# A change to a kernel

A Trainium2 kernel in raw Bass. Each change is traced through the code before it is run; then its result is given, and at the end why.

## The reference

~~~python
import jax, jax.numpy as jnp
from jax import lax
import numpy as np
D_MODEL = 1024
BATCH = 1
SEQ = 256
DEPTH = 2
N_MEM = 256
POOL_WINDOWS = (2, 4, 8, 16)
N_POOL_GROUPS = 4
POOL_WIDTH = D_MODEL // 2
POOL_GROUP = POOL_WIDTH // N_POOL_GROUPS
CONV_WIDTH = D_MODEL // 2
CONV_K = 3
N_XHEADS = 4
XHEAD_DIM = D_MODEL // N_XHEADS
D_FF = 2816
N_EXPERTS = 8
TOP_K = 2
D_FF_EXPERT = 3584
EPS = 1e-6
N_DENSE = (DEPTH + 1) // 2
N_MOE = DEPTH // 2
IN_WIDTH = POOL_WIDTH + 3 * CONV_WIDTH + 2 * D_MODEL
kernel_name = "hybrid_pool_shortconv_xattn_moe"
def rmsnorm(x, g):
    xf = x.astype(jnp.float32)
    y = xf * lax.rsqrt(jnp.mean(xf * xf, axis=-1, keepdims=True) + EPS)
    return (y * g.astype(jnp.float32)).astype(x.dtype)
def pool_mixer(u, w_group, scale):
    s = u.shape[1]
    uf = u.astype(jnp.float32)
    pos1 = jnp.arange(1, s + 1, dtype=jnp.float32)[None, :, None]
    outs = []
    for g, w in enumerate(POOL_WINDOWS):
        ug = uf[..., g * POOL_GROUP:(g + 1) * POOL_GROUP]
        cs = jnp.cumsum(ug, axis=1)
        lag = jnp.pad(cs, ((0, 0), (w, 0), (0, 0)))[:, :s]
        mean = (cs - lag) / jnp.minimum(pos1, float(w))
        outs.append(mean - ug)
    p = jnp.stack(outs, axis=2).astype(u.dtype)
    y = jnp.einsum('bsgc,gcd->bsgd', p, w_group)
    return y.reshape(u.shape) * scale
def short_conv(z, conv_w):
    s = z.shape[1]
    zp = jnp.pad(z, ((0, 0), (CONV_K - 1, 0), (0, 0)))
    y = conv_w[0] * zp[:, 0:s]
    for k in range(1, CONV_K):
        y = y + conv_w[k] * zp[:, k:k + s]
    return y
def cross_attention(h, mem_n, wq, wk, wv, wo):
    b, s, _ = h.shape
    m = mem_n.shape[1]
    q = (h @ wq).reshape(b, s, N_XHEADS, XHEAD_DIM)
    k = (mem_n @ wk).reshape(b, m, N_XHEADS, XHEAD_DIM)
    v = (mem_n @ wv).reshape(b, m, N_XHEADS, XHEAD_DIM)
    sc = jnp.einsum('bshd,bmhd->bhsm', q, k).astype(jnp.float32) * (XHEAD_DIM ** -0.5)
    p = jax.nn.softmax(sc, axis=-1).astype(v.dtype)
    o = jnp.einsum('bhsm,bmhd->bshd', p, v).reshape(b, s, D_MODEL)
    return o @ wo
def swiglu(h, wg, wu, wd):
    return (jax.nn.silu(h @ wg) * (h @ wu)) @ wd
def moe_ffn(h, w_router, wg, wu, wd):
    b, s, d = h.shape
    hf = h.reshape(b * s, d)
    logits = (hf @ w_router).astype(jnp.float32)
    topv, topi = lax.top_k(logits, TOP_K)
    wts = jax.nn.softmax(topv, axis=-1)
    gate = jnp.sum(jax.nn.one_hot(topi, N_EXPERTS, dtype=jnp.float32) * wts[..., None], axis=1)
    out = jnp.zeros_like(hf)
    for e in range(N_EXPERTS):
        out = out + gate[:, e:e + 1].astype(hf.dtype) * swiglu(hf, wg[e], wu[e], wd[e])
    return out.reshape(b, s, d)
def setup_inputs(seed: int = 0) -> dict:
    key = jax.random.key(seed)
    ks = jax.random.split(key, 32)
    f32 = jnp.float32
    def nrm(k, shape, fan_in):
        return jax.random.normal(k, shape, f32) * (fan_in ** -0.5)
    def gain(k, shape):
        return 1.0 + 0.05 * jax.random.normal(k, shape, f32)
    return {
        "x": jax.random.normal(ks[0], (BATCH, SEQ, D_MODEL), f32),
        "mem": jax.random.normal(ks[1], (BATCH, N_MEM, D_MODEL), f32),
        "g_mix": gain(ks[2], (DEPTH, D_MODEL)),
        "w_in": nrm(ks[3], (DEPTH, D_MODEL, IN_WIDTH), D_MODEL),
        "w_pool_group": nrm(ks[4], (DEPTH, N_POOL_GROUPS, POOL_GROUP, POOL_GROUP), POOL_GROUP),
        "pool_scale": gain(ks[5], (DEPTH, POOL_WIDTH)),
        "w_pool_out": nrm(ks[6], (DEPTH, POOL_WIDTH, D_MODEL), POOL_WIDTH),
        "conv_w": nrm(ks[7], (DEPTH, CONV_K, CONV_WIDTH), CONV_K),
        "w_conv_out": nrm(ks[8], (DEPTH, CONV_WIDTH, D_MODEL), CONV_WIDTH),
        "w_mix_out": nrm(ks[9], (DEPTH, D_MODEL, D_MODEL), D_MODEL),
        "g_xattn": gain(ks[10], (DEPTH, D_MODEL)),
        "g_mem": gain(ks[11], (DEPTH, D_MODEL)),
        "w_xq": nrm(ks[12], (DEPTH, D_MODEL, D_MODEL), D_MODEL),
        "w_xk": nrm(ks[13], (DEPTH, D_MODEL, D_MODEL), D_MODEL),
        "w_xv": nrm(ks[14], (DEPTH, D_MODEL, D_MODEL), D_MODEL),
        "w_xo": nrm(ks[15], (DEPTH, D_MODEL, D_MODEL), D_MODEL),
        "g_ffn": gain(ks[16], (DEPTH, D_MODEL)),
        "w_ff_gate": nrm(ks[17], (N_DENSE, D_MODEL, D_FF), D_MODEL),
        "w_ff_up": nrm(ks[18], (N_DENSE, D_MODEL, D_FF), D_MODEL),
        "w_ff_down": nrm(ks[19], (N_DENSE, D_FF, D_MODEL), D_FF),
        "w_router": nrm(ks[20], (N_MOE, D_MODEL, N_EXPERTS), D_MODEL),
        "w_e_gate": nrm(ks[21], (N_MOE, N_EXPERTS, D_MODEL, D_FF_EXPERT), D_MODEL),
        "w_e_up": nrm(ks[22], (N_MOE, N_EXPERTS, D_MODEL, D_FF_EXPERT), D_MODEL),
        "w_e_down": nrm(ks[23], (N_MOE, N_EXPERTS, D_FF_EXPERT, D_MODEL), D_FF_EXPERT),
        "g_final": gain(ks[24], (D_MODEL,)),
    }
def reference(x, mem, g_mix, w_in, w_pool_group, pool_scale, w_pool_out, conv_w, w_conv_out, w_mix_out,
              g_xattn, g_mem, w_xq, w_xk, w_xv, w_xo, g_ffn, w_ff_gate, w_ff_up, w_ff_down,
              w_router, w_e_gate, w_e_up, w_e_down, g_final):
    o_c = POOL_WIDTH
    o_b = o_c + CONV_WIDTH
    o_u = o_b + CONV_WIDTH
    o_g = o_u + CONV_WIDTH
    for l in range(DEPTH):
        h = rmsnorm(x, g_mix[l])
        z = h @ w_in[l]
        u_pool = z[..., :o_c]
        c_gate = z[..., o_c:o_b]
        b_gate = z[..., o_b:o_u]
        u_conv = z[..., o_u:o_g]
        gates = jax.nn.sigmoid(z[..., o_g:].astype(jnp.float32)).astype(x.dtype)
        y_pool = pool_mixer(u_pool, w_pool_group[l], pool_scale[l]) @ w_pool_out[l]
        y_conv = (b_gate * short_conv(c_gate * u_conv, conv_w[l])) @ w_conv_out[l]
        merged = gates[..., :D_MODEL] * y_pool + gates[..., D_MODEL:] * y_conv
        x = x + merged @ w_mix_out[l]
        h = rmsnorm(x, g_xattn[l])
        mem_n = rmsnorm(mem, g_mem[l])
        x = x + cross_attention(h, mem_n, w_xq[l], w_xk[l], w_xv[l], w_xo[l])
        h = rmsnorm(x, g_ffn[l])
        if l % 2 == 0:
            i = l // 2
            x = x + swiglu(h, w_ff_gate[i], w_ff_up[i], w_ff_down[i])
        else:
            i = l // 2
            x = x + moe_ffn(h, w_router[i], w_e_gate[i], w_e_up[i], w_e_down[i])
    return rmsnorm(x, g_final)
_drawn_inputs = setup_inputs
def setup_inputs(seed=0):
    import zlib
    import numpy as np
    out = dict(_drawn_inputs(seed))
    spreads = {}
    factors = {'g_xattn': 3.273, 'g_mem': 2.887}
    for name, (base, spread) in spreads.items():
        noise = np.random.default_rng([zlib.crc32(name.encode()), seed]).standard_normal(out[name].shape)
        drawn = base * np.exp(spread * noise) if base else spread * noise
        out[name] = __import__('jax').numpy.asarray(drawn.astype(out[name].dtype))
    for name, factor in factors.items():
        out[name] = (out[name] * factor).astype(out[name].dtype)
    return out
~~~

## The kernel

This version passes the check below. Parts that the changes do not touch are left out, as marked.

~~~python
import concourse.bass as bass
from concourse import mybir
F32 = mybir.dt.float32
F32R = mybir.dt.float32r
I32 = mybir.dt.int32
ALU = mybir.AluOpType
ACT = mybir.ActivationFunctionType
AX_X = mybir.AxisListType.X
P = 128
EPS = 1e-6
UNIT = 2048
RAW = 6
SPL = 3
SG = 3
CAP = 32 * SG
LOW = 32 * (SG - 1)
BIG = 3.0e38
HP = P // 2
QP = P // 4
FIRST = 7
# ... lines 21 to 24 left out
ROUNDS = 2
def trunk(nc, a, out):
    SEQ, D = a["x"].shape[1:]
    DEPTH = a["w_in"].shape[0]
    NT, KD = SEQ // P, D // P
    HALF = D // 2
    NG = HALF // P
    DFF = a["w_ff_gate"].shape[2]
    NE, DFE = a["w_e_gate"].shape[1], a["w_e_gate"].shape[3]
    NH = 4
    HD = D // NH
    C = 512
    WIDE = (512, 384)
    OVER = ROUNDS * NE
    COLS = NE - 1 + OVER + 1
    WINDOWS = (2, 4, 8, 16)
    PAD = max(WINDOWS)
    CK = a["conv_w"].shape[1]
    FH = DFF // 2
# ... lines 44 to 49 stand in the diff
        for k in range(0, kts, per):
            units.append((w, k, min(per, kts - k), col, cols))
    def add_square(w, chunks=(0, 1)):
# ... lines 53 to 79 left out
    U0 = len(units)
# ... lines 81 to 87 left out
    place_of = {}
    def place(name, shape, dt, where=None):
        size = 4
        for s in shape[1:]:
            size *= s
        if where is None:
            where = at["top"]
            at["top"] += (size + 63) // 64 * 64
        place_of[name] = where
        return nc.alloc_sbuf_tensor_at(name, shape, dt, offset=where)
# ... lines 98 to 102 left out
    kT = place("kT", [P, KD, SEQ], F32)
# ... lines 104 to 118 left out
    ring, ring_end = moe_top + 8192, at["top"]
    ident = place("ident", [P, P], F32)
# ... lines 121 to 127 left out
    rstd = place("rstd", [P, NORMS, NT], F32)
    mhalf = place("minus_half", [P, NT], F32)
    mx = place("max_s", [P, DEPTH, NH, NT], F32)
# ... lines 131 to 137 stand in the diff
    xm = place("mem_norm", [P, NT, D], F32, sc + 24576)
    rows = place("const_rows", [P, P], F32, sc + 8192)
    cg = place("c_gateT", [P, NG, SEQ], F32, sc)
    bg = place("b_gateT", [P, NG, SEQ], F32, sc + 4096)
    up = place("u_pool_pad", [P, NG, PAD + SEQ], F32, sc + 8192)
# ... lines 143 to 152 left out
    hg = place("h_tok", [P, NT, D], F32, place_of["kT"])
    m0 = moe_top
    def moe(name, shape, dt, region):
        t = place(name, shape, dt, region[0])
        n = 4
        for s in shape[1:]:
            n *= s
        region[0] += (n + 63) // 64 * 64
        assert region[0] <= region[1], name
        return t
    work = [m0, m0 + 6144]
    fixed = [m0 + 6144, m0 + 8192]
    small = [place_of["w_group"], place_of["w_group"] + 2048]
# ... lines 166 to 172 stand in the diff
    ones = moe("ones", [P, P], F32, fixed)
    wr2 = moe("w_rout_parts", [P, KD, 2 * NE], F32R, fixed)
    rev = moe("rev_index", [P, NT, NE], F32, small)
    rt = [moe(f"route{i}", [P, NT, NE], F32, small) for i in range(6)]
    rc = [moe(f"route_c{i}", [P, NT], F32, small) for i in range(9)]
    lgt = moe("logits", [P, NT, NE], F32, small)
    pos = moe("rank", [P, NT, NE], F32, small)
    gate = moe("gate", [P, NT, NE], F32, small)
    posv = moe("rank_of_visit", [P, NT, COLS], F32, small)
    gatev = moe("gate_of_visit", [P, NT, COLS], F32, small)
    above, within = [moe(f"rank_{n}", [P, NT, NE], F32, small) for n in ("above", "within")]
# ... lines 184 to 186 left out
    e_iota = moe("expert_iota", [P, NE], F32, tables)
    rank_of = moe("rank_of_visit_no", [P, NE], F32, tables)
    by_load = moe("rank_by_load", [P, NE], F32, tables)
    eid = moe("expert_of_visit", [P, NE], I32, tables)
    nvis = moe("last_visit", [P, 1], I32, tables)
    gc = moe("gate_slot", [P, 1], F32, tables)
    first_silu = moe("first_silu", [P, 1], F32, tables)
# ... lines 194 to 204 stand in the diff
    TURN = len(order)
    order += [("gate", 1, k) for k in range(4, KD)] + [("up", 1, k) for k in range(KD)]
    order += [("down", 0, k) for k in range(2, 8)] + [("down", 1, k) for k in range(4)]
    BODY = len(order)
    def first_of(w, g):
        return order.index((w, g, 0))
# ... lines 211 to 222 left out
    def covered(i):
        other = range(TURN, BODY) if i < TURN else range(TURN)
        return max(n for n in other if span[n][0] < span[i][1])
    names = """const_loaded mem_loaded mem_t1_loaded x_loaded wpg_loaded wrt_loaded gbc_loaded setup_done
        consts_done consts_used hi_ready lo_ready unit_used sumsq_ready rstd_ready xn_ready tp_done hi_evac
# ... lines 228 to 235 stand in the diff
        ctx.enter_context(nc.sbuf_tensor("arena", [P, arena_size // 4], F32))
        ps = ctx.enter_context(nc.psum_tensor("ps", [P, 8, 512], F32))
        s = {n: ctx.enter_context(nc.semaphore(n)) for n in names}
        raw_loaded = [ctx.enter_context(nc.semaphore(f"raw_loaded{i}")) for i in range(RAW)]
        moe_loaded = [ctx.enter_context(nc.semaphore(f"moe_loaded{i}")) for i in range(BODY)]
# ... lines 241 to 247 left out
        def bank(b):
            return ps[:, b, :]
# ... lines 250 to 254 left out
            return t[:, 0:nk * nn].rearrange("p (k n) -> p k n", k=nk)
        def cols(ap, c):
# ... lines 257 to 264 stand in the diff
        def groups_of(v):
            return SG - 1 if isinstance(v, int) and v in LIGHT else SG
        def landed(v):
            return every(v, 16, 16)
# ... lines 269 to 274 left out
        with nc.Block() as block:
            @block.sync
            def _(sp):
                def load_unit(u):
                    w, k, nk, col, nn = units[u]
                    if u >= RAW:
                        sp.wait_ge(s["lo_ready"], u - RAW + 1)
# ... lines 282 to 285 left out
                sp.dma_start(xm[:, 0, :], mem_rows[:, 0, :]).then_inc(s["mem_loaded"], 16)
                sp.dma_start(xm[:, 1:, :], mem_rows[:, 1:, :]).then_inc(s["mem_t1_loaded"], 16)
# ... lines 288 to 296 left out
                sp.dma_start(x[:], a["x"][0].rearrange("(t p) d -> p t d", p=P)).then_inc(s["x_loaded"], 16)
                load_unit(2)
# ... lines 299 to 304 stand in the diff
                        sp.dma_start(xm[:], mem_rows).then_inc(s["mem_loaded"], 16)
# ... lines 306 to 311 stand in the diff
                    w, g, k = order[i]
                    if w == "down":
                        r, n = WIDE[g] // P, words(i) // D
                        q, part = divmod(k, r // n)
                        r0 = 4 * WIDE[0] * g + q * WIDE[g]
                        src = a["w_e_down"][0][bass.ds(e, 1), r0:r0 + WIDE[g], :].rearrange("e (p r) n -> p (e r) n", r=r)
                        src = src[:, part * n:(part + 1) * n, :]
                        dst = unit_t[i][:].rearrange("p (r n) -> p r n", n=D)
                    else:
                        c0 = 4 * WIDE[0] * g
                        src = a["w_e_" + w][0][bass.ds(e, 1), k * P:(k + 1) * P, c0:c0 + 4 * WIDE[g]].rearrange("e p n -> p e n")
                        dst = unit_t[i][:].rearrange("p (r n) -> p r n", r=1)
                    sp.dma_start(dst, src).then_inc(moe_loaded[i], 16)
# ... lines 325 to 333 stand in the diff
                        sp.wait_ge(s["unit_used"], mix_start[-1])
                    elif 3 <= block < 7:
                        sp.wait_ge(s["lo_ready"], U0 - RAW + block - 3 + 1)
                    elif block == 7:
                        sp.wait_ge(s["scores_done"], NH * DEPTH)
                    elif block == 8:
                        sp.wait_ge(s["o_done"], NH * DEPTH)
                    elif 12 <= block < 14:
                        sp.wait_ge(s["lo_ready"], U0 - 2 + block - 12 + 1)
                    elif 14 <= block < 20:
                        sp.wait_ge(s["unit_used"], U0 - SPL + (block - 14) // 2 + 1)
                    elif block == 20:
                        sp.wait_ge(s["unit_used"], U0)
                left = 0
                for i in range(TURN):
# ... lines 349 to 351 left out
                    load_expert_unit(i, FIRST)
                for i in range(TURN, BODY):
                    ring_wait(i, 0)
# ... lines 355 to 369 stand in the diff
            def _(pool):
                chain = [0]
                def link(ins):
                    chain[0] += 1
                    ins.then_inc(s["pool_chain"], 1)
                    pool.wait_ge(s["pool_chain"], chain[0])
                link(pool.memset(ident[:], 0.0))
                link(pool.affine_select(out=ident[:], in_=ident[:], compare_op=ALU.not_equal, fill=1.0, base=0,
                                        pattern=[[-1, P]], channel_multiplier=1))
                link(pool.memset(mhalf[:], -0.5))
                link(pool.iota(inv[:, :, :], pattern=[[0, NG], [1, PAD]], base=1, channel_multiplier=0,
# ... lines 381 to 386 stand in the diff
                    pool.wait_ge(s["sumsq_ready"], parts)
                    link(pool.tensor_tensor(sst[:, n, 0, :], ss[:, n, 0, :], ss[:, n, 1, :], ALU.add))
                    link(pool.tensor_scalar(sst[:, n, 1, :], sst[:, n, 0, :], 1.0 / D, EPS, ALU.mult, ALU.add))
                    pool.tensor_tensor(rstd[:, n, :], sst[:, n, 1, :], mhalf[:], ALU.pow).then_inc(s["rstd_ready"], 1)
                def pads(u_first):
                    pool.wait_ge(s["unit_used"], u_first + 1)
# ... lines 393 to 404 left out
                link(pool.iota(rev[:, :, :], pattern=[[0, NT], [-1, NE]], base=NE, channel_multiplier=0,
                               allow_small_or_imprecise_dtypes=True))
# ... lines 407 to 412 stand in the diff
                          allow_small_or_imprecise_dtypes=True)
                for v, r in enumerate(RANK_OF_VISIT):
                    link(pool.memset(rank_of[:, v:v + 1], float(r)))
                root(7, 32)
                def over_e(r):
                    return r.unsqueeze(1).to_broadcast([P, NE, NE])
                less, at_visit, prod = table
                count, key, cap, eidf, over, any_over, none_over = row
# ... lines 421 to 429 left out
                def total(dst, m):
                    link(pool.tensor_tensor(m[:, :, 0:4], m[:, :, 0:4], m[:, :, 4:8], ALU.add))
                    link(pool.tensor_tensor(m[:, :, 0:2], m[:, :, 0:2], m[:, :, 2:4], ALU.add))
                    link(pool.tensor_tensor(dst, m[:, :, 0], m[:, :, 1], ALU.add))
# ... lines 434 to 462 left out
                pool.wait_ge(s["s_ready"], 1)
# ... lines 464 to 466 left out
                for t in range(NT):
                    per_visit(posv[:, t, 0:NE], within[:, t, :])
                fill_columns(posv, float(CAP), above[:]).then_inc(s["table_ready"], 1)
                pool.wait_ge(s["gate_ready"], 1)
# ... lines 471 to 476 stand in the diff
                def copy(dst, src, scale=1.0):
                    return act.activation(dst, src, ACT.Copy, scale=scale)
                def split_to(u):
                    while p.u <= min(u, U0 - 1):
                        n = p.u
                        act.wait_ge(raw_loaded[n % RAW], 16 * (n // RAW + 1))
                        if n >= SPL:
                            act.wait_ge(s["unit_used"], n - SPL + 1)
                        size = units[n][2] * units[n][4]
                        copy(whi[n % SPL][:, 0:size], raw[n % RAW][:, 0:size]).then_inc(s["hi_ready"], 1)
# ... lines 487 to 504 left out
                def evac_norm(dst, row, lo=0, hi=KD // 2):
                    for kk in range(lo, hi):
                        act.wait_ge(s["tp_done"], p.q + 1)
                        src = bank(6 + p.q % 2).rearrange("p (k t) -> p k t", k=2)
# ... lines 509 to 548 left out
                for l in range(DEPTH):
# ... lines 550 to 659 left out
                    if l == 0:
# ... lines 661 to 667 left out
                        for f in range(2):
                            for i, (c0, n) in enumerate(FCH):
# ... lines 670 to 678 left out
                                copy(Fh[:, 4 * i:4 * i + nf, :], st2[i % 2][:, 0:nf, :]).then_inc(s["hi_evac"], 1)
# ... lines 680 to 689 left out
                        copy(cols(vv, 0), pair(p.c).rearrange("p (t n) -> p t n", t=NT)).then_inc(pair_free[p.c % 3], 1)
                        p.c += 1
                def gathered(v):
# ... lines 693 to 715 stand in the diff
                def act_t_copy(g, v, n_groups):
                    w = n_groups * WIDE[g]
                    act.wait_ge(s["t_done"], every(v, NG2, g + 1))
# ... lines 719 to 725 stand in the diff
                act.wait_ge(s["sel_ready"], 1)
                act.activation(rc[3][:], rc[2][:], ACT.Exp).then_inc(s["exp2_done"], 1)
                act.activation(first_silu[:], mhalf[:, 0:1], ACT.Silu)
                gathered(0)
                act.wait_ge(s["zero_done"], 1)
# ... lines 731 to 734 left out
                last = act.value_load(nvis[0:1, 0:1], min_val=NE - 1, max_val=NE - 1 + OVER)
# ... lines 736 to 740 left out
            def _(dve):
                p = At()
                chain = [0]
                def link(ins):
                    chain[0] += 1
                    ins.then_inc(s["dve_chain"], 1)
                    dve.wait_ge(s["dve_chain"], chain[0])
# ... lines 748 to 989 left out
                def first_max(src, top, hot, tmp, r):
                    link(dve.tensor_reduce(top[:], src, AX_X, ALU.max))
                    for t in range(NT):
                        last = dve.scalar_tensor_tensor(out=tmp[:, t, :], in0=src[:, t, :], scalar=top[:, t:t + 1],
# ... lines 994 to 996 left out
                    for t in range(NT):
                        last = dve.tensor_scalar(hot[:, t, :], rev[:, t, :], r[:, t:t + 1], None, ALU.is_equal)
                    link(last)
                first_max(lg, rc[0], rt[0], rt[1], rc[4])
                link(dve.scalar_tensor_tensor(out=rt[2][:], in0=rt[0][:], scalar=-BIG, in1=lg, op0=ALU.mult, op1=ALU.add))
                first_max(rt[2][:], rc[1], rt[3], rt[1], rc[5])
                dve.tensor_tensor(rt[4][:], rt[0][:], rt[3][:], ALU.add).then_inc(s["hot_ready"], 1)
# ... lines 1004 to 1036 stand in the diff
                    n = WIDE[g]
                    dve.wait_ge(s["unit_used"], every(v, BODY, U0 + end_of("up", g)))
                    dve.wait_ge(s["silu_ready"], every(v, NG2, g + 1))
# ... lines 1040 to 1068 stand in the diff
                link(dve.reciprocal(rc[5][:], rc[4][:]))
                link(dve.tensor_tensor(rc[6][:], rc[3][:], rc[5][:], ALU.mult))
                for t in range(NT):
                    last = dve.tensor_scalar(rt[5][:, t, :], rt[3][:, t, :], rc[6][:, t:t + 1], None, ALU.mult)
# ... lines 1073 to 1080 left out
                last = dve.value_load(nvis[0:1, 0:1], min_val=NE - 1, max_val=NE - 1 + OVER)
# ... lines 1082 to 1085 left out
            def _(pe):
# ... lines 1087 to 1093 left out
                def chunk_t(n_units, xs, ready, between=None):
                    take_pair()
                    o = tiles_of(p.c)
                    for j in range(n_units):
# ... lines 1098 to 1100 left out
                        for k in range(nk):
                            ready(k0 + k)
                            for d in range(nn // P):
                                for n, (wi, xi) in enumerate(PASSES):
                                    first = j == 0 and k == 0 and n == 0
                                    last = j == n_units - 1 and k == nk - 1 and n == 2
# ... lines 1107 to 1346 left out
                pe.matmul(bank(1)[:, 0:2 * NE], ones[:], both, start=True, stop=True).then_inc(s["count_done"], 1)
                def gather(n):
                    pe.wait_ge(s["s_ready"], n)
                    for k in range(KD):
                        o = bank(3 + k // 4)[:, (k % 4) * P:(k % 4 + 1) * P]
                        for t in range(NT):
                            ins = pe.matmul(o, hg[:, t, k * P:(k + 1) * P], S[:, t, :], start=t == 0, stop=t == NT - 1)
                        if k % 4 == 3:
                            ins.then_inc(s["g_done"], 1)
                def unit_landed(i, v):
                    pe.wait_ge(moe_loaded[i], landed(v))
                def gate_up(i, v, n_groups):
                    w_name, g, k = order[i]
                    n = WIDE[g]
                    b0 = 3 if w_name == "up" else 0
# ... lines 1362 to 1369 stand in the diff
                    if w_name == "gate" and g == 0 and k % 4 == 0:
                        pe.wait_ge(s[f"he{k // 4}_ready"], every(v, 1, 1))
# ... lines 1372 to 1376 left out
                    ins.then_inc(s["unit_used"], 1)
                def act_t_(g, v, n_groups):
                    pe.wait_ge(s["act_ready"], every(v, NG2, g + 1))
# ... lines 1380 to 1382 left out
                    ins.then_inc(s["t_done"], 1)
                def down(i, v, n_groups):
                    _, g, part = order[i]
# ... lines 1386 to 1391 stand in the diff
                    for k in range(n):
                        for h in range(n_groups):
                            lhs = aT[g][:, h * r + b0 + k, q0 * QP:(q0 + 1) * QP]
                            for q in range(4):
                                ins = pe.matmul(o[q * QP:(q + 1) * QP, h * 256:(h + 1) * 256], lhs,
                                                w[:, k, q * 256:(q + 1) * 256],
# ... lines 1398 to 1439 stand in the diff
                    visit(v)
                visit(last, groups_of(NE - 1), more=False)
        PIECES = [(c, t) for t in range(NT) for c in range(2)]
        with nc.Block() as block:
            @block.scalar
            def _(act):
                used = groups_of(NE - 1) * QP
# ... lines 1447 to 1449 left out
                ins.then_inc(s["tail_y32"], 1)
                for c, done in enumerate(("tail_y32", "tail_y32d")):
                    act.wait_ge(s[done], 1)
                    act.activation(yh[0:used, c * C:(c + 1) * C], y32[0:used, c * C:(c + 1) * C], ACT.Copy, scale=gc[0:used, 0:1]
                                   ).then_inc(s["tail_y"], 1)
                for n, (c, t) in enumerate(PIECES):
                    act.wait_ge(s["tail_x"], n + 1)
                    act.activation(xn[:, t, c * C:(c + 1) * C], x[:, t, c * C:(c + 1) * C], ACT.Square,
                                   accum_out=ss[:, 8, c, t:t + 1]).then_inc(s["tail_ss"], 1)
# ... lines 1459 to 1462 left out
            def _(dve):
                used = groups_of(NE - 1) * QP
# ... lines 1465 to 1473 left out
                for n, (c, t) in enumerate(PIECES):
                    dve.wait_ge(s["tail_sc"], n + 1)
                    xs = x[:, t, c * C:(c + 1) * C]
                    dve.tensor_tensor(xs, xs, bank(n), ALU.add).then_inc(s["tail_x"], 1)
# ... lines 1478 to 1526 left out
~~~

## The check

Each version is built for the chip and then run in the instruction-level simulator with its race detector on. The run must end, and the outputs must be finite and agree with the reference within bounds. A version can fail by a data race, a semaphore race, a deadlock, NaN or inf, wrong values, a read of memory that it has not written, or a refusal by the build. The simulator fills memory that was never written with NaN and refuses most reads of bytes that still belong to an earlier tile.

## Change 1, to the kernel above

~~~diff
--- before.py
+++ after.py
@@ -44,6 +44,8 @@
     FT = FH // P
     FCH = [(c, min(C, FH - c)) for c in range(0, FH, C)]
     assert NT == 2 and KD == 8 and NG == 4 and DEPTH == 2 and FH % P == 0 and DFE == 4 * sum(WIDE)
+    slot_rows_dram = nc.dram_tensor("rows_by_visit", [COLS * CAP, D], F32, kind="Internal").ap()
+    rows_visit = slot_rows_dram.rearrange("(v r) d -> v r d", r=CAP)
     units = []
     def add_units(w, kts, col, cols):
         per = UNIT // cols if cols == C else 4
@@ -131,7 +133,7 @@
     nmx = place("neg_max", [P, DEPTH, NH, NT], F32)
     sm = place("sum_s", [P, DEPTH, NH, NT], F32)
     rs = place("rsum_s", [P, DEPTH, NH, NT], F32)
-    place("act_tok1", [P, C], F32)
+    zeros = place("act_tok1", [P, C], F32)
     assert at["top"] <= nc.sbuf_usable_end, (at["top"], nc.sbuf_usable_end)
     arena_size = at["top"] - nc.sbuf_base
     xn = place("x_norm", [P, NT, D], F32, sc)
@@ -166,7 +168,8 @@
     tables = [place_of["act_tok1"], place_of["act_tok1"] + 2048]
     late = [place_of["a_hi"], place_of["a_hi"] + 8192]
     act_t = moe("act_tok", [P, SG * WIDE[0]], F32, work)
-    y32 = place("y_slots", [P, D], F32, m0)
+    hrow = place("h_slot_rows", [P, D], F32, place_of["kT"])
+    y32 = place("y_slots", [P, D], F32, place_of["kT"] + 4096)
     gbc = place("g_rows", [P, D], F32, m0)
     iota = moe("iota_slots", [P, P], F32, fixed)
     tri = moe("strict_upper", [P, P], F32, fixed)
@@ -194,11 +197,20 @@
     he = moe("h_slots", [P, KD, CAP], F32, late)
     S = moe("sel_tok", [P, NT, P], F32, late)
     ST = moe("sel_slot", [P, SEQ], F32R, late)
+    visit_no, visit_of, own_row, over_row = [moe(f"row_part{i}", [P, NE], F32, late) for i in range(4)]
+    row_in, row_over = [moe(f"row_of_pick{i}", [P, NT, NE], F32, late) for i in range(2)]
+    row_of = moe("row_of", [P, 2, NT], F32, late)
+    before_last = moe("before_last", [P, 2, NT], F32, late)
+    pick_gate = moe("gate_of_pick", [P, 2, NT], F32, late)
+    h_row = moe("h_row_index", [P, 2, NT], I32, late)
+    y_row = moe("y_row_index", [P, 2, NT], I32, late)
     yh = place("y_hi", [P, D], F32R, place_of["mem_hi"])
     yl = place("y_lo", [P, D], F32R, place_of["mem_hi"] + 4096)
     aT = [place("actT", [P, SG * WIDE[0] // P, P], F32, place_of["mem_lo"]),
           place("actT_end", [P, SG * WIDE[1] // P, P], F32, m0)]
     gfin = place("g_final_rows", [P, D], F32, ring)
+    picked = place("y_of_pick", [P, 2, NT, D], F32, ring + 6144)
+    PICKED_UNIT = 25
     order = []
     order += [("gate", 0, k) for k in range(KD)] + [("up", 0, k) for k in range(KD)]
     order += [("gate", 1, k) for k in range(4)] + [("down", 0, k) for k in range(2)]
@@ -228,8 +240,8 @@
         pads_ready pooled_ready group_done conv_ready yc_ready merged_f merged_ready scores_done max_ready
         exp_done probs_ready o_done o_ready ff_ready dve_chain pool_chain wrh_ready wrl_ready
         x_half count_done hg_ready logits_done hot_ready gatev_ready sel_ready rank_done exp2_done visits_ready count_ready eid_ready table_ready gate_ready
-        zero_done t_done g_done sc_done ts_done silu_ready he0_ready he1_ready yact_done ydve_done yhi_ready act_ready
-        actT_ready y_ready xadd_done st_ready s_ready tail_y32 tail_y32d tail_y tail_yl tail_sc tail_x tail_ss tail_r
+        zero_done rows_zeroed h_stored h_loaded y_stored row_done picked_loaded pick_ready t_done g_done ts_done silu_ready he0_ready he1_ready yact_done ydve_done act_ready
+        actT_ready st_ready s_ready last_s_ready tail_y32 tail_y32d tail_y tail_yl tail_sc tail_x tail_ss tail_r
         tail_xg tail_o tail_o1 gfin_loaded stored""".split()
     import contextlib
     with contextlib.ExitStack() as ctx:
@@ -257,8 +269,8 @@
             return ap[:, :, c * C:(c + 1) * C]
         NG2 = len(WIDE)
         T_AFTER = (end_of("up", 0) + 1, end_of("up", 1) + 1)
-        SCATTER_AFTER, SCATTER_BANKS = 2, (3, 4, 6, 7)
-        ST_AFTER = first_of("up", 0) - 1
+        ST_AFTER = first_of("up", 1) - 1
+        Y_AFTER = TURN + 3
         GATHER_AFTER = BODY - 2
         def every(v, per, n):
             return v * per + n
@@ -299,6 +311,10 @@
                 load_unit(3)
                 sp.dma_start(wpg[:], a["w_pool_group"][0].rearrange("g c d -> c g d")).then_inc(s["wpg_loaded"], 16)
                 sp.dma_start(wrt[:], a["w_router"][0].rearrange("(k p) e -> p k e", p=P)).then_inc(s["wrt_loaded"], 16)
+                sp.wait_ge(s["setup_done"], 1)
+                blocks = slot_rows_dram.rearrange("(b p) (c n) -> b p c n", p=P, n=C)
+                assert COLS * CAP % P == 0
+                sp.dma_start(rows_visit[COLS - 1, 0:LOW, :].rearrange("r (c n) -> (r c) n", n=C), zeros[:]).then_inc(s["y_stored"], 16)
                 for u in range(4, U0):
                     if u == q_start[0] + 4:
                         sp.wait_ge(s["merged_ready"], 2)
@@ -306,6 +322,8 @@
                         sp.wait_ge(s["group_done"], 1)
                         sp.dma_start(wpg[:], a["w_pool_group"][1].rearrange("g c d -> c g d")).then_inc(s["wpg_loaded"], 16)
                     load_unit(u)
+                    if u < 4 + COLS * CAP // P:
+                        sp.dma_start(blocks[u - 4], zeros[:].unsqueeze(1).to_broadcast([P, 2, C])).then_inc(s["rows_zeroed"], 16)
                 sp.wait_ge(s["merged_ready"], 2 * DEPTH)
                 sp.dma_start(gbc[:], a["g_ffn"][1:2, :].broadcast_to([P, D])).then_inc(s["gbc_loaded"], 16)
                 def load_expert_unit(i, e):
@@ -325,9 +343,24 @@
                 def ring_wait(i, v):
                     n = covered(i) - (BODY if i < TURN else 0)
                     sp.wait_ge(s["unit_used"], every(v, BODY, U0 + n + 1))
-                def load(e, v):
+                def load_rows(v, n_groups):
+                    sp.wait_ge(s["h_stored"], 16 * 2 * NT)
+                    n = n_groups * QP
+                    src = rows_visit[bass.ds(v, 1), 0:n, :].rearrange("v r d -> r (v d)")
+                    sp.dma_start(hrow[0:n, :], src).then_inc(s["h_loaded"], 16)
+                def store_rows(v, n_groups):
+                    for done in ("yact_done", "ydve_done"):
+                        sp.wait_ge(s[done], every(v, 1, 0))
+                    n = n_groups * QP
+                    dst = rows_visit[bass.ds(v - 1, 1), 0:n, :].rearrange("v r d -> r (v d)")
+                    sp.dma_start(dst, y32[0:n, :]).then_inc(s["y_stored"], 16)
+                def load(e, v, n_groups=SG, after_groups=SG):
                     for i in range(BODY):
                         ring_wait(i, v)
+                        if i == 0:
+                            load_rows(v, n_groups)
+                        elif i == Y_AFTER:
+                            store_rows(v, after_groups)
                         load_expert_unit(i, e)
                 def trunk_left(block):
                     if block == 1:
@@ -355,15 +388,17 @@
                     load_expert_unit(i, FIRST)
                 sp.wait_ge(s["eid_ready"], 1)
                 for v in range(1, NE - 1):
-                    load(sp.value_load(eid[0:1, v:v + 1], min_val=0, max_val=NE - 1), v)
+                    load(sp.value_load(eid[0:1, v:v + 1], min_val=0, max_val=NE - 1), v,
+                         groups_of(v), groups_of(v - 1))
                 sp.wait_ge(s["visits_ready"], 1)
                 last = sp.value_load(nvis[0:1, 0:1], min_val=NE - 1, max_val=NE - 1 + OVER)
                 with sp.If(last > NE - 1):
                     for r in range(ROUNDS):
                         with sp.Fori(0, NE) as e:
                             load(e, e + (NE - 1 + r * NE))
-                load(sp.value_load(eid[0:1, NE - 1:NE], min_val=0, max_val=NE - 1), last)
-                sp.wait_ge(s["unit_used"], every(last, BODY, U0 + TURN + 1))
+                load(sp.value_load(eid[0:1, NE - 1:NE], min_val=0, max_val=NE - 1), last, groups_of(NE - 1))
+                sp.wait_ge(s["unit_used"], every(last, BODY, U0 + PICKED_UNIT + 1))
+                sp.wait_ge(s["y_stored"], every(last, 16, 16))
                 sp.dma_start(gfin[:], a["g_final"].rearrange("(a d) -> a d", a=1).broadcast_to([P, D])
                              ).then_inc(s["gfin_loaded"], 16)
             @block.gpsimd
@@ -381,6 +416,7 @@
                                allow_small_or_imprecise_dtypes=True))
                 for g, w in enumerate(WINDOWS):
                     link(pool.tensor_scalar(inv[:, g, :], inv[:, g, :], float(w), None, ALU.min))
+                link(pool.memset(zeros[:], 0.0))
                 pool.memset(rows[ROWS:, :], 0.0).then_inc(s["setup_done"], 1)
                 pool.wait_ge(s["setup_done"], 1)
                 def root(n, parts):
@@ -407,6 +443,8 @@
                 link(pool.memset(ones[:], 1.0))
                 link(pool.affine_select(out=tri[:], in_=ones[:], compare_op=ALU.is_gt, fill=0.0, base=0,
                                         pattern=[[1, P]], channel_multiplier=-1))
+                pool.wait_ge(s["rows_zeroed"], 16 * (COLS * CAP // P))
+                pool.wait_ge(s["y_stored"], 16)
                 pool.memset(iota[:, CAP:], -float(NE * SEQ))
                 pool.memset(gc[:], 0.0).then_inc(s["setup_done"], 1)
                 pool.iota(e_iota[:, :], pattern=[[1, NE]], base=0, channel_multiplier=0,
@@ -471,6 +509,53 @@
                 for t in range(NT):
                     per_visit(gatev[:, t, 0:NE], gate[:, t, :])
                 fill_columns(gatev, 0.0, gate[:]).then_inc(s["gatev_ready"], 1)
+                pool.wait_ge(s["gatev_ready"], 1)
+                def over_t(r):
+                    return r[:].unsqueeze(1).to_broadcast([P, NT, NE])
+                link(pool.tensor_copy(visit_no[:], e_iota[:]))
+                link(pool.tensor_scalar(visit_no[:, NE - 1:NE], any_over[:, 0:1], float(OVER), float(NE - 1), ALU.mult, ALU.add))
+                link(pool.tensor_tensor(prod[:], at_visit[:].rearrange("p v e -> p e v"), over_e(visit_no[:]), ALU.mult))
+                total(visit_of[:], prod)
+                link(pool.tensor_scalar(own_row[:], visit_of[:], float(CAP), -1.0, ALU.mult, ALU.add))
+                link(pool.tensor_scalar(over_row[:], e_iota[:], float(CAP), float((NE - 1) * CAP - 1), ALU.mult, ALU.add))
+                link(pool.tensor_scalar(row_over[:], above[:], float(CAP), float((NE - 1) * CAP), ALU.is_gt, ALU.mult))
+                link(pool.tensor_tensor(row_over[:], row_over[:], above[:], ALU.add))
+                link(pool.tensor_tensor(row_over[:], row_over[:], over_t(over_row), ALU.add))
+                link(pool.tensor_tensor(row_in[:], pos[:], over_t(own_row), ALU.add))
+                link(pool.tensor_tensor(row_over[:], row_over[:], row_in[:], ALU.subtract))
+                link(pool.tensor_scalar(within[:], above[:], 0.0, None, ALU.is_gt))
+                link(pool.tensor_tensor(row_over[:], row_over[:], within[:], ALU.mult))
+                link(pool.tensor_tensor(row_in[:], row_in[:], row_over[:], ALU.add))
+                for c, hot in enumerate((rt[0], rt[3])):
+                    link(pool.tensor_tensor(row_over[:], row_in[:], hot[:], ALU.mult))
+                    for n in (4, 2):
+                        link(pool.tensor_tensor(row_over[:, :, 0:n], row_over[:, :, 0:n], row_over[:, :, n:2 * n], ALU.add))
+                    link(pool.tensor_tensor(row_of[:, c, :], row_over[:, :, 0], row_over[:, :, 1], ALU.add))
+                pool.tensor_copy(h_row[:], row_of[:]).then_inc(s["row_done"], 1)
+                pool.wait_ge(s["row_done"], 1)
+                for c in range(2):
+                    for t in range(NT):
+                        pool.indirect_dma_start(slot_rows_dram[:, :], bass.IndirectOffsetOnAxis(ap=h_row[:, c, t:t + 1], axis=0),
+                                                hg[:, t, :], None).then_inc(s["h_stored"], 16)
+                link(pool.tensor_scalar(key[:, 0:1], visit_no[:, NE - 1:NE], float(CAP), None, ALU.mult))
+                flat_row = row_of[:].rearrange("p c t -> p (c t)")
+                link(pool.tensor_tensor(before_last[:].rearrange("p c t -> p (c t)"), flat_row,
+                                        key[:, 0:1].to_broadcast([P, 2 * NT]), ALU.subtract))
+                link(pool.tensor_scalar(before_last[:], before_last[:], 0.0, None, ALU.is_lt))
+                for c, g in enumerate((rc[5], rc[6])):
+                    link(pool.tensor_tensor(pick_gate[:, c, :], g[:], before_last[:, c, :], ALU.mult))
+                no_row = float((COLS - 1) * CAP)
+                link(pool.tensor_scalar(row_of[:], row_of[:], no_row, None, ALU.subtract))
+                link(pool.tensor_tensor(row_of[:], row_of[:], before_last[:], ALU.mult))
+                link(pool.tensor_scalar(row_of[:], row_of[:], no_row, None, ALU.add))
+                pool.wait_ge(s["gfin_loaded"], 16)
+                pool.tensor_copy(y_row[:], row_of[:]).then_inc(s["row_done"], 1)
+                pool.wait_ge(s["row_done"], 2)
+                for c in range(2):
+                    for t in range(NT):
+                        pool.indirect_dma_start(picked[:, c, t, :], None, slot_rows_dram[:, :],
+                                                bass.IndirectOffsetOnAxis(ap=y_row[:, c, t:t + 1], axis=0)
+                                                ).then_inc(s["picked_loaded"], 16)
             @block.scalar
             def _(act):
                 p = At()
@@ -693,23 +778,19 @@
                     act.wait_ge(s["g_done"], every(v, 2, 1))
                     copy(he[:, 0:4, :], bank(3).rearrange("p (k c) -> p k c", c=P)[:, :, 0:CAP]
                          ).then_inc(s["he0_ready"], 1)
-                def y_hi(v, n_groups):
-                    used = n_groups * QP
+                def y_out(v, n_groups):
                     act.wait_ge(s["unit_used"], every(v, BODY, U0))
+                    if not isinstance(v, int) or v > 1:
+                        act.wait_ge(s["y_stored"], every(v, 16, 0))
                     for q in range(2):
                         for g in range(n_groups):
                             ins = copy(y_rows(g, q), y_piece(g, q))
                     ins.then_inc(s["yact_done"], 1)
-                    for c, done in enumerate(("yact_done", "ydve_done")):
-                        act.wait_ge(s[done], every(v, 1, 1))
-                        copy(yh[0:used, c * C:(c + 1) * C], y32[0:used, c * C:(c + 1) * C], gc[0:used, 0:1]).then_inc(s["yhi_ready"], 1)
                 def silu(g, v, n_groups):
                     n = WIDE[g]
                     act.wait_ge(s["unit_used"], every(v, BODY, U0 + end_of("gate", g)))
                     if g:
                         act.wait_ge(s["t_done"], every(v, NG2, g))
-                    else:
-                        act.wait_ge(s["y_ready"], every(v, 2, 2))
                     act.activation(act_t[:, 0:n_groups * n].rearrange("p (h b c) -> p h b c", h=n_groups, c=P),
                                    ps[:, 0:n_groups, 0:n].rearrange("p h (c b) -> p h b c", c=P), ACT.Silu
                                    ).then_inc(s["silu_ready"], 1)
@@ -719,7 +800,8 @@
                     copy(aT[g][:].rearrange("p f c -> p (f c)")[:, 0:w],
                          ps[:, 3:6, :].rearrange("p a b -> p (a b)")[:, 0:w]).then_inc(s["actT_ready"], 1)
                 def visit(v, n_groups=SG, after_groups=SG):
-                    y_hi(v, after_groups)
+                    if not isinstance(v, int) or v:
+                        y_out(v, after_groups)
                     for g in range(NG2):
                         silu(g, v, n_groups)
                         act_t_copy(g, v, n_groups)
@@ -1004,33 +1086,24 @@
                 h_rows(1)
                 link(dve.tensor_tensor(rc[8][:], rc[1][:], rc[0][:], ALU.subtract))
                 dve.tensor_tensor(rc[2][:], rc[8][:], rstd[:, NORMS - 2, :], ALU.mult).then_inc(s["sel_ready"], 1)
-                def select(n, ranks):
+                def select(n, ranks, ready):
                     for t in range(NT):
                         ins = dve.tensor_scalar(S[:, t, :], iota[:], ranks[:, t, n], None, ALU.is_equal)
-                    ins.then_inc(s["s_ready"], 1)
+                    ins.then_inc(s[ready], 1)
                 def gathered(v):
                     dve.wait_ge(s["g_done"], every(v, 2, 2))
                     dve.tensor_copy(he[:, 4:, :], bank(4).rearrange("p (k c) -> p k c", c=P)[:, :, 0:CAP]
                                     ).then_inc(s["he1_ready"], 1)
-                def y_lo(v, n_groups):
-                    used = n_groups * QP
+                def y_out(v, n_groups):
                     dve.wait_ge(s["unit_used"], every(v, BODY, U0))
+                    if not isinstance(v, int) or v > 1:
+                        dve.wait_ge(s["y_stored"], every(v, 16, 0))
                     for q in range(2, 4):
                         for g in range(n_groups):
                             ins = dve.tensor_copy(y_rows(g, q), y_piece(g, q))
                     ins.then_inc(s["ydve_done"], 1)
-                    for c in range(2):
-                        cc = slice(c * C, (c + 1) * C)
-                        dve.wait_ge(s["yhi_ready"], every(v, 2, c + 1))
-                        dve.scalar_tensor_tensor(out=yl[0:used, cc], in0=y32[0:used, cc], scalar=gc[0:used, 0:1],
-                                                 in1=yh[0:used, cc].bitcast(F32), op0=ALU.mult, op1=ALU.subtract).then_inc(s["y_ready"], 1)
-                def add_piece(n, v):
-                    dve.wait_ge(s["sc_done"], every(v, 4, n + 1))
-                    t, c = n // 2, n % 2
-                    xs = x[:, t, c * C:(c + 1) * C]
-                    dve.tensor_tensor(xs, xs, bank(SCATTER_BANKS[n]), ALU.add).then_inc(s["xadd_done"], 1)
-                def slot_rows(v):
-                    dve.wait_ge(s["ts_done"], every(v, 1, 1))
+                def slot_rows():
+                    dve.wait_ge(s["ts_done"], 1)
                     dve.tensor_copy(ST[:], bank(5)[:, 0:SEQ])
                     dve.tensor_copy(gc[:], bank(5)[:, SEQ:SEQ + 1]).then_inc(s["st_ready"], 1)
                 def act_rows(g, v, n_groups):
@@ -1040,29 +1113,39 @@
                     rows_ = act_t[:, 0:n_groups * n].rearrange("p (h b c) -> p h b c", h=n_groups, c=P)
                     dve.tensor_tensor(rows_, rows_, ps[:, 3:3 + n_groups, 0:n].rearrange("p h (c b) -> p h b c", c=P),
                                       ALU.mult).then_inc(s["act_ready"], 1)
+                def add_picked():
+                    dve.wait_ge(s["row_done"], 2)
+                    dve.wait_ge(s["picked_loaded"], 16 * 2 * NT)
+                    for c in range(2):
+                        for t in range(NT):
+                            last_add = dve.scalar_tensor_tensor(out=x[:, t, :], in0=picked[:, c, t, :], scalar=pick_gate[:, c, t:t + 1],
+                                                                in1=x[:, t, :], op0=ALU.mult, op1=ALU.add)
+                        link(last_add)
                 def visit(v, n_groups=SG, after_groups=SG, more=True):
-                    y_lo(v, after_groups)
-                    for n in range(4):
-                        add_piece(n, v)
-                    slot_rows(v)
+                    if not isinstance(v, int) or v:
+                        y_out(v, after_groups)
+                    if not more:
+                        dve.wait_ge(s["table_ready"], 1)
+                        select(bass.ds(v, 1), posv, "last_s_ready")
                     act_rows(0, v, n_groups)
-                    if more:
-                        dve.wait_ge(s["table_ready"], 1)
-                        select(bass.ds(every(v, 1, 1), 1), posv)
+                    if not more:
+                        slot_rows()
                     act_rows(1, v, n_groups)
                     if more:
                         gathered(every(v, 1, 1))
+                    else:
+                        add_picked()
                 dve.wait_ge(s["rank_done"], 1)
                 rk = bank(0)[:, 0:NT * NE].rearrange("p (t e) -> p t e", t=NT)
                 link(dve.scalar_tensor_tensor(out=pos[:], in0=rk, scalar=1.0, in1=rt[4][:], op0=ALU.add,
                                               op1=ALU.mult))
-                select(slice(FIRST, FIRST + 1), pos)
+                select(slice(FIRST, FIRST + 1), pos, "s_ready")
                 dve.wait_ge(s["count_done"], 1)
                 dve.tensor_copy(rt[1][:], bank(1)[:, 0:NT * NE].rearrange("p (t e) -> p t e", t=NT)
                                 ).then_inc(s["count_ready"], 1)
                 for y in (yh, yl):
-                    dve.memset(y[CAP:, :].bitcast(F32), 0.0)
-                dve.memset(ps[:, 6:8, :], 0.0).then_inc(s["zero_done"], 1)
+                    ins = dve.memset(y[LOW:, :].bitcast(F32), 0.0)
+                ins.then_inc(s["zero_done"], 1)
                 gathered(0)
                 dve.wait_ge(s["exp2_done"], 1)
                 link(dve.tensor_scalar(rc[4][:], rc[3][:], 1.0, None, ALU.add))
@@ -1362,8 +1445,7 @@
                     if k == 0 and w_name == "gate" and g:
                         pe.wait_ge(s["silu_ready"], every(v, NG2, g))
                     elif k == 0 and w_name == "up" and g == 0:
-                        pe.wait_ge(s["xadd_done"], every(v, 4, 4))
-                        pe.wait_ge(s["st_ready"], every(v, 1, 1))
+                        pe.wait_ge(s["he1_ready"], every(v, 1, 1))
                     elif k == 0 and w_name == "up":
                         pe.wait_ge(s["actT_ready"], every(v, NG2, g))
                     unit_landed(i, v)
@@ -1386,6 +1468,9 @@
                     r, n = WIDE[g] // P, words(i) // D
                     q0, b0 = divmod(part * n, r)
                     pe.wait_ge(s["actT_ready"], every(v, NG2, g + 1))
+                    if g == 0 and part == 0:
+                        for done in ("yact_done", "ydve_done"):
+                            pe.wait_ge(s[done], every(v, 1, 0))
                     unit_landed(i, v)
                     w = unit_t[i][:].rearrange("p (r n) -> p r n", n=D)
                     o = ps[:, 6:8, :].rearrange("p a b -> p (a b)")
@@ -1398,42 +1483,42 @@
                                                 start=g == 0 and part == 0 and k == 0 and h % 2 == 0,
                                                 stop=i == BODY - 1 and k == n - 1, skip_group_check=True)
                     ins.then_inc(s["unit_used"], 1)
-                def scatter(v):
-                    pe.wait_ge(s["he1_ready"], every(v, 1, 1))
-                    pe.wait_ge(s["y_ready"], every(v, 2, 2))
-                    for n, b in enumerate(SCATTER_BANKS):
-                        t, c = n // 2, n % 2
-                        for m, y in enumerate((yh, yl)):
-                            ins = pe.matmul(bank(b), ST[:, t * P:(t + 1) * P], y[:, c * C:(c + 1) * C],
-                                            start=m == 0, stop=m == 1)
-                        ins.then_inc(s["sc_done"], 1)
                 def slot_t(v):
                     pe.wait_ge(s["gatev_ready"], 1)
+                    pe.wait_ge(s["last_s_ready"], 1)
                     for t in range(NT):
                         pe.transpose(bank(5)[:, t * P:(t + 1) * P], S[:, t, :], ident[:])
                     for t in range(NT):
                         ins = pe.matmul(bank(5)[:, SEQ:SEQ + 1], S[:, t, :],
-                                        gatev[:, t, bass.ds(every(v, 1, 0), 1)], start=t == 0, stop=t == NT - 1)
+                                        gatev[:, t, bass.ds(v, 1)], start=t == 0, stop=t == NT - 1)
                     ins.then_inc(s["ts_done"], 1)
+                def rows_t(v, n_groups):
+                    pe.wait_ge(s["h_loaded"], every(v, 16, 0))
+                    n = n_groups * QP
+                    for k in range(KD):
+                        o = bank(3 + k // 4)[:, (k % 4) * P:(k % 4) * P + n]
+                        ins = pe.transpose(o, hrow[0:n, k * P:(k + 1) * P], ident[0:n, 0:n])
+                        if k % 4 == 3:
+                            ins.then_inc(s["g_done"], 1)
                 keep_clock(4)
                 pe.wait_ge(s["hg_ready"], NT)
                 gather(1)
                 pe.wait_ge(s["zero_done"], 1)
                 pe.wait_ge(s["count_ready"], 1)
-                def visit(v, n_groups=SG, more=True):
+                def visit(v, n_groups=SG, next_groups=SG, more=True):
                     for i in range(BODY):
+                        if i == ST_AFTER + 1 and not more:
+                            pe.wait_ge(s["st_ready"], 1)
                         (down if order[i][0] == "down" else gate_up)(i, v, n_groups)
-                        if i == SCATTER_AFTER:
-                            scatter(v)
-                        if i == ST_AFTER:
+                        if i == ST_AFTER and not more:
                             slot_t(v)
                         for g in range(NG2):
                             if i == T_AFTER[g]:
                                 act_t_(g, v, n_groups)
                         if more and i == GATHER_AFTER:
-                            gather(every(v, 1, 2))
+                            rows_t(every(v, 1, 1), next_groups)
                 for v in range(STEADY):
-                    visit(v, groups_of(v))
+                    visit(v, groups_of(v), groups_of(v + 1))
                 pe.wait_ge(s["visits_ready"], 1)
                 last = pe.value_load(nvis[0:1, 0:1], min_val=NE - 1, max_val=NE - 1 + OVER)
                 with pe.Fori(STEADY, last) as v:
~~~

### Trace

1. The diff, hunk by hunk.
 - DRAM `slot_rows_dram` [2304, 1024]: COLS = 7+16+1 = 24, CAP = 96. `rows_visit` is its per-visit view.
 - `act_tok1` is named `zeros`. `hrow` sits at kT and `y32` at kT+4096, both over `hg`.
 - Index tiles go in `late`; `picked` goes at ring+6144.
 - Semaphores rows_zeroed, h_stored, h_loaded, y_stored, row_done, picked_loaded, last_s_ready and pick_ready come in; sc_done, y_ready, yhi_ready and xadd_done go.
 - ST_AFTER and Y_AFTER change.
 - SP gains the zero stores, `load_rows` and `store_rows`.
 - Pool gains the memset of `zeros`, two waits, row arithmetic, four scatters and four gathers.
 - ScalarE and VectorE get `y_out`. VectorE selects S before visit 0 and then only at the last visit, and runs `add_picked`.
 - PE drops `scatter`, gains `rows_t`, and down waits on y.

2. Space in `late`. he 8·96·4 = 3072, S 1024 and ST 1024 make 5120. Four padded 64 B tiles, two more and five more add 704. The total of 5824 is below 8192.

3. Row arithmetic. `own_row = visit*96 - 1` plus the 1-based `pos` gives the slot row. For overflow round 1 at expert e, the wanted row is (2·8-1+e)·96 + above-96-1. The code gives above + 7·96 + e·96 + 7·96 - 1, which is equal. Row numbers stay below 2304 and are exact in fp32.

4. Is `hg` overwritten too early by `hrow` or `y32`? `load_rows` waits `h_stored` at 16·2·2 = 64, all four scatters. `y32` is first written by `y_out(1)`, after `unit_used` reaches BODY+U0. The last unit of visit 0 follows `rows_t(1)`, which waits `h_loaded` 16, itself behind h_stored 64. PE's own gather reads `hg` before visit 0. That chain holds.

5. y_stored counts. The first zero store gives 16; the store in load(v) brings it to 16+16v. `y_out(v)` for v = 2 waits 32, reached by the store in load(1). SP's end waits 16·last+16, reached by the store in load(last). The yact_done and ydve_done waits want v, and y_out runs once for each v ≥ 1. No count is off.

6. Can SP and PE wait on each other? With TURN = 22 and BODY = 44, Y_AFTER is 25. load(v) there needs y_out(v), which needs visit v-1 finished and, for v > 1, the store made in load(v-1). rows_t at unit 42 needs load_rows of the next visit, issued after unit `covered(0)`; the spans are not printed, so that index cannot be read. PE's down part 0 waits for y_out(v), which for v > 1 needs the store made in load(v-1). No cycle appears in the printed lines.

7. PSUM after the removed waits.
 - `up` of group 0 formerly waited on xadd_done and st_ready; it now waits `he1_ready`. That covers the VectorE read of bank 4; ScalarE's read of bank 3 is covered by he0_ready at the gate.
 - slot_t writes bank 5 after unit 25. Down units 20 and 21 have already waited actT_ready 2v+1, so ScalarE has left banks 3 to 5. Unit 26 then waits st_ready.
 - Banks 6 and 7 are no longer zeroed, yet down keeps `start` on the first matmul per bank and quadrant, which by the Trainium skill's PSUM page clears the bits so that later columns overwrite.

8. `rows_t` with 64 rows leaves columns 64 to 95 of each block unwritten, and he copies 0:CAP. These columns hold earlier up or act_t data, so they are finite, and a two-group visit should not use them; the exact lhs lines are left out. In the reverse case hrow rows 64 to 95 hold earlier rows, also written.

9. `picked` covers ring+6144 to ring+22528. The gate and up units from TURN on are 6144 B each if they restart at the ring start; 23 to 25 then lie there, and SP waits U0+26 before gfin. Pool waits gfin_loaded before the gathers, and all y stores landed before that. VectorE waits picked_loaded 64 and row_done 2. Only the spans are unseen.

10. Is `zeros` still read when `tables` are written? Pool waits rows_zeroed 16·18 and y_stored 16 before e_iota and gc, so these reads are over. SP waits setup_done 1 before reading, and the memset is linked ahead of that increment.

11. Do the zero stores overlap one another? The first DMA writes `rows_visit[COLS - 1, 0:LOW, :]`, that is rows 23·96 = 2208 to 2271. The loop writes `blocks[u - 4]` for u = 4 to 21, blocks 0 to 17. Block 17 is rows 2176 to 2303 and contains all of 2208 to 2271. Both write the same DRAM bytes.

12. Does anything order the two? Between them SP executes load_unit waits: `sp.wait_ge(s["lo_ready"], u - RAW + 1)`. The printed producers of these do not depend on y_stored. The first printed wait on y_stored is Pool's, beside its wait on rows_zeroed, hence after both writes. Both DMAs are on SP's queue. The Trainium skill's DMA page states that one queue or engine does not order the writes of two DMAs, and that nothing orders DMAs across the 16 engines. The first store's own completion semaphore is not waited on in between. Unless the `lo_ready` waits also cover the first store, this is a write-after-write hazard, though both write zeros, so the values cannot expose it.

13. The four scatters are also unordered among themselves, and each names `slot_rows_dram[:, :]`. Their actual rows are distinct, since each (token, pick) pair has its own slot. If accesses are judged by actual rows they do not conflict; by whole operand they would. The finding does not depend on it.

14. Weighing. Counts, values, PSUM order and space close. The likely fault is the pair of zero stores on rows 2208 to 2271, met early in the trunk. It escapes if writes on one queue count as ordered. The forecast is a data race on `slot_rows_dram`.

Verdict before the run: it fails with a data race (chance of passing: 42 in 100).

### Result

The version passed the check. It also gave the right result on a Trainium2 chip.

## Why change 1 passed

A near version produced NaN or inf:

~~~text
NonfiniteError: h_by_visit has 12288 nan elements, 18.75%
~~~

From that version to this one (the hunks that bear on the fault; 5 others are left out):

~~~diff
--- before.py
+++ after.py
@@ -315,7 +313,7 @@
                 sp.dma_start(wrt[:], a["w_router"][0].rearrange("(k p) e -> p k e", p=P)).then_inc(s["wrt_loaded"], 16)
                 sp.wait_ge(s["setup_done"], 1)
-                for v in (NE - 1, COLS - 1):
-                    sp.dma_start(h_visit[v, 0:LOW, :].rearrange("r (c n) -> (r c) n", n=C), zeros[:]).then_inc(s["h_zeroed"], 16)
-                sp.dma_start(y_visit[COLS - 1, 0:LOW, :].rearrange("r (c n) -> (r c) n", n=C), zeros[:]).then_inc(s["y_stored"], 16)
+                blocks = slot_rows_dram.rearrange("(b p) (c n) -> b p c n", p=P, n=C)
+                assert COLS * CAP % P == 0
+                sp.dma_start(rows_visit[COLS - 1, 0:LOW, :].rearrange("r (c n) -> (r c) n", n=C), zeros[:]).then_inc(s["y_stored"], 16)
                 for u in range(4, U0):
                     if u == q_start[0] + 4:
@@ -325,4 +323,6 @@
                         sp.dma_start(wpg[:], a["w_pool_group"][1].rearrange("g c d -> c g d")).then_inc(s["wpg_loaded"], 16)
                     load_unit(u)
+                    if u < 4 + COLS * CAP // P:
+                        sp.dma_start(blocks[u - 4], zeros[:].unsqueeze(1).to_broadcast([P, 2, C])).then_inc(s["rows_zeroed"], 16)
                 sp.wait_ge(s["merged_ready"], 2 * DEPTH)
                 sp.dma_start(gbc[:], a["g_ffn"][1:2, :].broadcast_to([P, D])).then_inc(s["gbc_loaded"], 16)
@@ -347,5 +347,5 @@
                     sp.wait_ge(s["h_stored"], 16 * 2 * NT)
                     n = n_groups * QP
-                    src = h_visit[bass.ds(v, 1), 0:n, :].rearrange("v r d -> r (v d)")
+                    src = rows_visit[bass.ds(v, 1), 0:n, :].rearrange("v r d -> r (v d)")
                     sp.dma_start(hrow[0:n, :], src).then_inc(s["h_loaded"], 16)
                 def store_rows(v, n_groups):
@@ -444,5 +444,5 @@
                 link(pool.affine_select(out=tri[:], in_=ones[:], compare_op=ALU.is_gt, fill=0.0, base=0,
                                         pattern=[[1, P]], channel_multiplier=-1))
-                pool.wait_ge(s["h_zeroed"], 16 * 2)
+                pool.wait_ge(s["rows_zeroed"], 16 * (COLS * CAP // P))
                 pool.wait_ge(s["y_stored"], 16)
                 pool.memset(iota[:, CAP:], -float(NE * SEQ))
~~~

The riskiest place is `load_rows`. It reads `rows_visit[bass.ds(v, 1), 0:n, :]`, all 64 or 96 rows of a visit, while the scatters write only rows that hold a pick. The remaining rows must already hold something finite.

The loop at `if u < 4 + COLS * CAP // P:` supplies that: u = 4 to 21 stores 18 blocks of 128 rows, all 24·96 = 2304. Pool passes `pool.wait_ge(s["rows_zeroed"], 16 * (COLS * CAP // P))`, that is 288, before it issues any scatter. `load_rows` then waits `h_stored` at 64. Zeros, picks and read are therefore ordered by completion counts.

The near version zeroed only `for v in (NE - 1, COLS - 1)`, rows 0 to 63 of each. Its message counts 12288 NaN as 18.75%, so the read held 65536 elements: 64 rows of 1024, of which 12 rows were NaN. That matches a two-group read of `h_visit` with 52 rows filled, likely a light visit other than those two; the message does not name the visit. The deciding rule, that unwritten memory holds NaN, comes from the check; the message shows it applying to DRAM.

The passing version also gave the right result on the chip.

The trace in hindsight. Step 14 went wrong in its forecast. The overlap that steps 11 and 12 found is real and is in the passing version: rows 2208 to 2271 are written by the first zero store and again by block 17, with no wait on `y_stored` between them. By the DMA skill page their common queue alone does not order the two, yet the check reported no race. Step 12 took the pair as unordered without following SP's `lo_ready` waits: before block 17 they stand behind `raw_loaded` of loads that SP issued after the first store, and by the DMA page each engine's increment lands only after its earlier writes, so the first store has landed by then. The printed code shows that the overlap does no harm to the values: both sources are `zeros[:]`, and Pool waits `rows_zeroed` at 288 and `y_stored` at 16 before any scatter.

No step asked who writes the rows of a visit that no pick fills. Step 8 treated only unwritten PSUM columns and called older `hrow` rows written; step 10 followed reads of `zeros`, not the coverage of its stores. Comparing `0:n` in `load_rows` with the 18 blocks would have closed that risk. The recounts in steps 2, 3, 5 and 11 hold.

To carry over. When a sparse scatter feeds a fixed-size read, check that every row read is initialised and that the initialisation completes before the scatter. When two DMA writes of one queue overlap, check whether a wait between them already implies that the first has landed, also through the completion of a later DMA of that queue on the same engines, before forecasting a failure.
